# A change to a kernel

A Trainium2 kernel in Tile. Each change is traced through the code before it is run; then its result is given, and at the end why.

## The inputs

From the reference program:

~~~python
D_MODEL = 1024
BATCH = 1
SEQ = 1024
DEPTH = 2
GRID_W = 64
CTX_LEN = 256
N_MIXERS = 3
Q_BLOCK = 128
ROPE_THETA = 10000.0
LN_EPS = 1e-5
RMS_EPS = 1e-6
D_FF = 4 * D_MODEL
MLA_HEADS = 8
MLA_Q_RANK = 512
MLA_KV_RANK = 256
MLA_NOPE = 128
MLA_ROPE = 64
MLA_V = 128
NA_HEADS = 16
NA_HEAD_DIM = D_MODEL // NA_HEADS
NA_WIN_ROWS = 8
NA_WIN_COLS = 16
GQA_HEAD_DIM = 128
GQA_Q_HEADS = D_MODEL // GQA_HEAD_DIM
GQA_KV_HEADS = GQA_Q_HEADS // 4
GQA_GROUP = GQA_Q_HEADS // GQA_KV_HEADS
kernel_name = "hybrid_mla_na_gqa_dit_trunk"
_drawn_inputs = setup_inputs
def setup_inputs(seed: int = 0) -> dict:
    key = jax.random.key(seed)
    ks = iter(jax.random.split(key, 32))
    beta = (8.0 * DEPTH) ** -0.25
    n_a = len(range(0, DEPTH, N_MIXERS))
    n_b = len(range(1, DEPTH, N_MIXERS))
    n_c = len(range(2, DEPTH, N_MIXERS))
    D = D_MODEL
    def nrm(shape, s=1.0):
        return jax.random.normal(next(ks), shape, jnp.float32) * s
    def w(shape, fan_in, g=1.0):
        return nrm(shape, g * fan_in ** -0.5)
    def gain(shape):
        return 1.0 + nrm(shape, 0.05)
    return {
        "x": nrm((BATCH, SEQ, D)),
        "c": nrm((BATCH, D)),
        "ctx": nrm((BATCH, CTX_LEN, D)),
        "c_ctx": nrm((D,)),
        "ada_w": w((DEPTH, D, 6 * D), D),
        "ada_b": nrm((DEPTH, 6 * D), 0.02),
        "ln1_g": gain((DEPTH, D)),
        "ln1_b": nrm((DEPTH, D), 0.02),
        "ln2_g": gain((DEPTH, D)),
        "ln2_b": nrm((DEPTH, D), 0.02),
        "mlp_w1": w((DEPTH, D, D_FF), D),
        "mlp_w2": w((DEPTH, D_FF, D), D_FF, beta),
        "mla_w_dq": w((n_a, D, MLA_Q_RANK), D),
        "mla_q_norm": gain((n_a, MLA_Q_RANK)),
        "mla_w_uq": w((n_a, MLA_Q_RANK, MLA_HEADS * (MLA_NOPE + MLA_ROPE)), MLA_Q_RANK),
        "mla_w_dkv": w((n_a, D, MLA_KV_RANK + MLA_ROPE), D),
        "mla_kv_norm": gain((n_a, MLA_KV_RANK)),
        "mla_w_ukv": w((n_a, MLA_KV_RANK, MLA_HEADS * (MLA_NOPE + MLA_V)), MLA_KV_RANK),
        "mla_w_o": w((n_a, MLA_HEADS * MLA_V, D), MLA_HEADS * MLA_V, beta),
        "na_w_qkv": w((n_b, D, 3 * NA_HEADS * NA_HEAD_DIM), D),
        "na_b_qkv": nrm((n_b, 3 * NA_HEADS * NA_HEAD_DIM), 0.02),
        "na_rpb": nrm((n_b, NA_HEADS, 2 * NA_WIN_ROWS - 1, 2 * NA_WIN_COLS - 1), 0.1),
        "na_w_o": w((n_b, NA_HEADS * NA_HEAD_DIM, D), NA_HEADS * NA_HEAD_DIM, beta),
        "gqa_w_qkv": w((n_c, D, (GQA_Q_HEADS + 2 * GQA_KV_HEADS) * GQA_HEAD_DIM), D),
        "gqa_q_norm": gain((n_c, GQA_HEAD_DIM)),
        "gqa_k_norm": gain((n_c, GQA_HEAD_DIM)),
        "gqa_w_o": w((n_c, GQA_Q_HEADS * GQA_HEAD_DIM, D), GQA_Q_HEADS * GQA_HEAD_DIM, beta),
    }
def setup_inputs(seed=0):
    import zlib
    import numpy as np
    out = dict(_drawn_inputs(seed))
    spreads = {}
    factors = {'mla_w_dq': 2.907,
     'mla_q_norm': 8.0,
     'mla_w_uq': 2.906,
     'mla_kv_norm': 8.0,
     'na_b_qkv': 8.0,
     'na_rpb': 22.166}
    for name, (base, spread) in spreads.items():
        noise = np.random.default_rng([zlib.crc32(name.encode()), seed]).standard_normal(out[name].shape)
        drawn = base * np.exp(spread * noise) if base else spread * noise
        out[name] = __import__('jax').numpy.asarray(drawn.astype(out[name].dtype))
    for name, factor in factors.items():
        out[name] = (out[name] * factor).astype(out[name].dtype)
    return out
~~~

## The kernel

This version passes the check below. Parts that the changes do not touch are left out, as marked.

~~~python
import math
from contextlib import ExitStack
import numpy as np
import concourse.bass as bass
import concourse.tile as tile
from concourse import mybir
from concourse.masks import make_identity
F32 = mybir.dt.float32
F32R = mybir.dt.float32r
AF = mybir.ActivationFunctionType
ALU = mybir.AluOpType
AX = mybir.AxisListType.X
PSUM = bass.MemoryType.PSUM
DRAM = bass.MemoryType.DRAM
P = 128
D = 1024
KD = 8
NCTX = 256
NLAT = 1024
NTOK = NCTX + NLAT
GR = [(0, 256), (256, 512), (768, 512)]
ALPHA = math.sqrt(2.0)
LN_EPS = 1e-5
RMS_EPS = 1e-6
H0 = 8
SCALE0 = 192.0 ** -0.5
NFF = 32
NEG = -1e30
def grp_of(t):
    for g, (o, n) in enumerate(GR):
        if o <= t * P < o + n:
            return g, t * P - o
    raise ValueError(t)
class Trunk:
    def __init__(self, tc, ins, out):
        self.tc = tc
        self.nc = tc.nc
        self.a = ins
        self.out = out
    def f(self, ap):
        return ap.bitcast(F32)
    def split_ps(self, hi, lo, ps):
        nc = self.nc
        nc.scalar.copy(hi, ps)
        nc.vector.tensor_tensor(lo, ps, self.f(hi), op=ALU.subtract)
    def split_sb(self, hi, lo, src, hi_eng="act", lo_eng="pool"):
        nc = self.nc
        h = nc.scalar.copy(hi, src) if hi_eng == "act" else nc.vector.tensor_copy(hi, src)
        e = nc.gpsimd if lo_eng == "pool" else nc.vector
        return h, e.tensor_tensor(lo, src, self.f(hi), op=ALU.subtract)
    def mm3(self, out, ah, al, bh, bl, first, last, more=False):
        mm = self.nc.tensor.matmul
        mm(out, lhsT=ah, rhs=bh, start=first, stop=False, skip_group_check=more)
        mm(out, lhsT=ah, rhs=bl, start=False, stop=False, skip_group_check=more)
        return mm(out, lhsT=al, rhs=bh, start=False, stop=last, skip_group_check=more)
    def after(self, f, *ins):
        with ExitStack() as es:
            for i in ins:
                es.enter_context(self.tc.issue_after(i.ins))
            return f()
    def setup(self, es):
        nc, tc, a = self.nc, self.tc, self.a
        cp = es.enter_context(tc.tile_pool(name="const", bufs=1))
        self.cp = cp
        edge = es.enter_context(tc.tile_pool(name="edge", bufs=1, side="right"))
        nc.vector.memset(edge.tile([P, 56], F32, name="edge"), 0.0)
        self.dp = es.enter_context(tc.tile_pool(name="dram", bufs=1, space=DRAM))
        self.wp = es.enter_context(tc.tile_pool(name="wring", bufs=1))
        self.psp = es.enter_context(tc.tile_pool(name="psum", bufs=1, space=PSUM))
        cv = cp.tile([P, KD, 2], F32, name="cv")
        nc.scalar.dma_start(cv, a["cvec"])
        self.ident = cp.tile([P, P], F32, name="ident")
        make_identity(nc, self.ident)
        self.expo = cp.tile([P, 1], F32, name="expo")
        nc.vector.memset(self.expo, -0.5)
        self.sT = cp.tile([P, KD, 32], F32, name="sT")
        nc.vector.memset(self.sT, 0.0)
        e = cp.tile([P, KD, 2], F32, name="cve")
        nc.scalar.activation(e, cv, AF.Exp, scale=-1.0)
# ... lines 80 to 82 left out
        self.mc = [[cp.tile([P, 16, 2], F32, name=f"mc{l}{g}") for g in range(3)] for l in range(2)]
        self.hs = [[cp.tile([P, 2, KD], F32, name=f"hs{i}{v}") for v in range(2 if i != 2 else 1)] for i in range(3)]
        self.grow = [[self.dp.tile([2, D], F32, name=f"grow{l}{i}") for i in range(2)] for l in range(2)]
    def consts(self):
        nc, cp, a = self.nc, self.cp, self.a
        self.cols = cp.tile([P, 4, 2, KD], F32, name="cols")
        nc.sync.dma_start(self.cols, a["lncols"])
        self.bcol = cp.tile([P, 24], F32, name="bcol")
        nc.sync.dma_start(self.bcol, a["bqkv"])
        self.bqs = cp.tile([P, 8], F32, name="bqs")
        nc.vector.tensor_scalar(self.bqs, self.bcol[:, 0:8], 0.125, None, op0=ALU.mult)
    def bank(self, tag, name, shape=(P, 512)):
        return self.psp.tile(list(shape), F32, tag=tag, bufs=2 if tag == "t" else 3, name=name)
    def wload(self, src, shape, nm, hi_eng="act", lo_eng="pool"):
        raw = self.wp.tile(shape, F32, tag="raw", bufs=3, name=f"raw{nm}")
        self.nc.sync.dma_start(raw, src)
        h = self.wp.tile(shape, F32R, tag="wh", bufs=2, name=f"wh{nm}")
        lo = self.wp.tile(shape, F32R, tag="wl", bufs=2, name=f"wl{nm}")
        self.split_sb(h, lo, raw, hi_eng, lo_eng)
        return h, lo
    def mods(self, pool, l, g, early=None):
# ... lines 104 to 106 left out
        if first:
            bias = pool.tile([P, 2, 512], F32, tag="adab", bufs=1, name="adab00")
            nc.scalar.dma_start(bias[0:64], a["adab0"])
        def step(k, hv=0):
# ... lines 111 to 120 left out
            else:
                w = pool.tile([P, 2048], F32, tag="adaw", bufs=2, name=f"adaw{l}{g}{k}")
# ... lines 123 to 127 left out
        def fin(hv=0):
# ... lines 129 to 132 left out
            else:
                both = pool.tile([P, 2, 512], F32, tag="adab", bufs=1, name=f"adab{l}{g}")
# ... lines 135 to 168 left out
    def fold_cols(self, i):
        nc = self.nc
        gcol, bcol = self.cols[:, i, 0, :], self.cols[:, i, 1, :]
        l = 0 if i == 0 else 1
        if i == 1:
            sc, sh = self.mc[1][0][:, 8:16, :], self.mc[1][0][:, 0:8, :]
        else:
            sc, sh = self.mc[l][2][:, 0:8, :], self.mc[l][1][:, 8:16, :]
        for v, t in enumerate(self.hs[i]):
            nc.vector.tensor_tensor(t[:, 0, :], gcol, sc[:, :, v], op=ALU.mult)
            nc.vector.tensor_tensor(t[:, 1, :], bcol, sc[:, :, v], op=ALU.mult)
            nc.vector.tensor_tensor(t[:, 1, :], t[:, 1, :], sh[:, :, v], op=ALU.add)
    def rope(self, pool, out, src, t, nh):
# ... lines 182 to 185 left out
        t1 = pool.tile([P, nh, 64], F32, tag="rp1", bufs=2, name="rp1")
        t2 = pool.tile([P, nh, 64], F32, tag="rp2", bufs=2, name="rp2")
# ... lines 188 to 194 left out
    def rstd(self, out, in_, mul, eps):
        nc = self.nc
        nc.vector.tensor_scalar(out, in_, mul, eps, op0=ALU.mult, op1=ALU.add)
        nc.gpsimd.tensor_tensor(out, out, self.expo, op=ALU.pow)
    def p1(self, es):
        nc, tc, a = self.nc, self.tc, self.a
        ckp = es.enter_context(tc.tile_pool(name="ckp", bufs=1, side="right"))
        self.ck = [[ckp.tile([P, 3, n], F32R, name=f"ck{g}{b}") for b in range(2)] for g, (o, n) in enumerate(GR)]
        with ExitStack() as q:
            cqp = q.enter_context(tc.tile_pool(name="cqp", bufs=1, reuse_waits="tile"))
            self.rc = cqp.tile([P, 8, 64], F32, name="rc")
            self.rs = cqp.tile([P, 8, 64], F32, name="rs")
            qn = cqp.tile([P, 512], F32, name="qn")
            kn = cqp.tile([P, 256], F32, name="kn")
            ap = q.enter_context(tc.tile_pool(name="adap", bufs=1))
            def early(i, hv):
                if hv == 0:
                    return cqp.tile([P, 2, 2, 512], F32, tag=f"cq{1 + i // 2}{i % 2}", bufs=1, name=f"adawe{i}")
                return ap.tile([P, 2, 2, 512], F32, tag="adaw", bufs=2, name=f"adawf{i}")
# ... lines 214 to 216 left out
            self.cq = [[cqp.tile([P, 4, n], F32R, tag=f"cq{g}{b}", bufs=1, name=f"cq{g}{b}") for b in range(2)]
                       for g, (o, n) in enumerate(GR)]
            with ExitStack() as s:
                wp = s.enter_context(tc.tile_pool(name="wdq", bufs=1))
                xrs = []
                def load_x(sg):
                    xr = wp.tile([P, KD, 256], F32, tag="xr", bufs=2, name=f"xr{sg}")
                    nc.sync.dma_start(xr, a["xT"][sg])
                    xrs.append(xr)
                load_x(0)
                wq = []
                for k in range(KD):
                    w = self.wp.tile([P, 832], F32, tag="raw", bufs=3, name=f"wr{k}")
                    ld = nc.sync.dma_start(w, a["wdqkv"][k])
                    h = wp.tile([P, 832], F32R, name=f"wdh{k}")
                    lo = wp.tile([P, 832], F32R, name=f"wdl{k}")
# ... lines 233 to 237 left out
                def later():
                    nc.sync.dma_start(self.rc, a["ropec"])
                    nc.sync.dma_start(self.rs, a["ropes"])
                    nc.sync.dma_start(qn, a["qnorm"].partition_broadcast(P))
                    nc.sync.dma_start(kn, a["kvnorm"].partition_broadcast(P))
                    self.consts()
                self.after(later, ld)
                for sg in range(5):
# ... lines 246 to 253 left out
                    for k in range(KD):
                        nc.vector.tensor_scalar(xr[:, k, :], xr[:, k, :], self.mc[0][0][:, 8 + k, v:v + 1],
                                                self.mc[0][0][:, k, v:v + 1], op0=ALU.mult, op1=ALU.add)
                        h = wp.tile([P, 256], F32R, tag="hh", bufs=9, name=f"hh{sg}{k}")
                        lo = wp.tile([P, 256], F32R, tag="hl", bufs=9, name=f"hl{sg}{k}")
# ... lines 259 to 261 left out
                    for tt in range(2):
# ... lines 263 to 272 left out
                        cqn = wp.tile([P, 4, P], F32, tag="cqn", bufs=2, name=f"cqn{t}")
                        sq = cqn.rearrange("p a b -> p (a b)")
                        st = self.cp.tile([P, 4], F32, tag="st", bufs=3, name=f"st{t}")
# ... lines 276 to 282 left out
                        ckn = wp.tile([P, 384], F32, tag="ckn", bufs=2, name=f"ckn{t}")
# ... lines 284 to 288 left out
                        else:
                            kp = wp.tile([P, 1, 64], F32, tag="kp", bufs=1, name=f"kp{t}")
# ... lines 291 to 304 left out
    def p1b(self):
        nc, tc, a = self.nc, self.tc, self.a
        self.qd = [[self.dp.tile([P, 2, n], F32, name=f"qd{h}_{g}") for g, (o, n) in enumerate(GR)]
                   for h in range(H0)]
        self.qs = [[self.dp.tile([P, n], F32, name=f"qs{h}_{g}") for g, (o, n) in enumerate(GR)]
                   for h in range(H0)]
        with tc.tile_pool(name="p1b", bufs=1, reuse_waits="tile") as sp:
            def pe(hg):
                h, lo = self.wload(a["wuqp"][hg], [P, 4, 256], f"p{hg}")
                for g, (o, n) in enumerate(GR):
                    qr = []
                    for i in range(n // P):
# ... lines 317 to 322 left out
                        r = sp.tile([P, 4, 2, 64], F32, tag="qr", bufs=8, name=f"qr{hg}{t}")
                        if g == 0:
                            nc.scalar.copy(r[:, :, 0, :], pp.rearrange("p (a b) -> p a b", b=64))
                        else:
                            x = sp.tile([P, 4, 64], F32, tag="qx", bufs=2, name=f"qx{hg}{t}")
# ... lines 328 to 331 left out
                    for hh in range(4):
# ... lines 333 to 335 left out
                        st = sp.tile([P, 512], F32R, tag="qst", bufs=2, name=f"qst{hg}{g}{hh}")
# ... lines 337 to 341 left out
            def nope(pr):
                h, lo = self.wload(a["wuqn"][pr], [P, 4, 256], f"n{pr}")
                for h2 in range(2):
                    hs = slice(h2 * P, (h2 + 1) * P)
                    for g, (o, n) in enumerate(GR):
                        pp = self.bank("d", f"pn{pr}{h2}{g}")
                        ch, cl = self.cq[g]
                        for k in range(4):
                            self.mm3(pp[:, 0:n], h[:, k, hs], lo[:, k, hs], ch[:, k, :], cl[:, k, :], k == 0, k == 3)
                        st = sp.tile([P, 2, 512], F32R, tag="qn", bufs=3, name=f"qnn{pr}{h2}{g}")
                        self.split_ps(st[:, 0, 0:n], st[:, 1, 0:n], pp[:, 0:n])
                        nc.scalar.dma_start(self.qd[pr * 2 + h2][g], self.f(st[:, :, 0:n]))
# ... lines 354 to 359 left out
    def attn0(self):
        nc, tc, a = self.nc, self.tc, self.a
        self.od = [self.dp.tile([P, H0, 256], F32, name=f"od{i}") for i in range(5)]
        with ExitStack() as es:
            ap, v0, kp, qp, sp, v1 = (es.enter_context(tc.tile_pool(name=n, bufs=1, reuse_waits="tile"))
                                      for n in ("at0a", "at0v", "at0k", "at0q", "at0", "at0w"))
            def proj(pr):
                wh, wl = self.wload(a["wukv"][pr], [P, 2, 512], f"kv{pr}")
                ks, vs = [[None] * 3, [None] * 3], [None] * 10
                def key(h2, g):
                    n = GR[g][1]
                    hs = slice(h2 * P, (h2 + 1) * P)
                    kh = kp.tile([P, n], F32R, tag=f"kh{g}", bufs=2, name=f"kh{pr}{h2}{g}")
                    kl = kp.tile([P, n], F32R, tag=f"kl{g}", bufs=2, name=f"kl{pr}{h2}{g}")
                    pj = self.bank("u", f"pj{pr}{h2}{g}")
                    ch, cl = self.ck[g]
                    for k in range(2):
                        self.mm3(pj[:, 0:n], wh[:, k, hs], wl[:, k, hs], ch[:, k, :], cl[:, k, :], k == 0, k == 1)
                    self.split_ps(kh, kl, pj[:, 0:n])
                    ks[h2][g] = (kh, kl)
                def val(t):
                    g, off = grp_of(t)
                    vp = v1 if pr % 2 else v0
                    vh = vp.tile([P, 256], F32R, tag="vh", bufs=10, name=f"vh{pr}{t}")
                    vl = vp.tile([P, 256], F32R, tag="vl", bufs=10, name=f"vl{pr}{t}")
# ... lines 385 to 395 left out
            def load_q(h, g):
                n = GR[g][1]
                q = qp.tile([P, 2, 512], F32R, tag="q", bufs=4, name=f"q{h}{g}")
                nc.sync.dma_start(self.f(q[:, :, 0:n]), self.qd[h][g])
                s = qp.tile([P, 512], F32R, tag="qs", bufs=4, name=f"qs{h}{g}")
                nc.sync.dma_start(self.f(s[:, 0:n]), self.qs[h][g])
                return q, s
            def softmax(h, t, q, kt, gks):
# ... lines 404 to 406 left out
                st = sp.tile([P, 6], F32, tag="st", bufs=8, name=f"st{h}{t}")
                p = sp.tile([P, NTOK], F32, tag="p", bufs=5, name=f"p{h}{t}")
# ... lines 409 to 428 left out
            def pv(h, h2, pair, ps_, nb, vs):
                po = self.bank("u", f"po{h}{pair}", (P, 256))
                hs = slice(h2 * P, (h2 + 1) * P)
                for b in range(0, nb, 2):
# ... lines 433 to 437 left out
                    th = sp.tile([P, 2, 256], F32R, tag="th", bufs=6, name=f"th{h}{pair}{b}")
                    tl = sp.tile([P, 2, 256], F32R, tag="tl", bufs=6, name=f"tl{h}{pair}{b}")
# ... lines 440 to 443 left out
                o = sp.tile([P, 256], F32, tag="o", bufs=2, name=f"o{h}{pair}")
# ... lines 445 to 450 left out
            for h in range(H0):
# ... lines 452 to 463 left out
                for pair in range(5):
                    pl = [softmax(h, t, qs_[grp_of(t)[0]], ks[h2], [0] if pair == 0 else [0, 1, 2])
                          for t in (pair * 2, pair * 2 + 1)]
                    if pend is not None:
                        pv(*pend)
                    pend = (h, h2, pair, pl, 2 if pair == 0 else 10, vs)
                    want = total * (h2 * 5 + pair + 1) // 9
                    if h2 == 0 and pair == 3:
                        want = max(want, 3)
                    while todo and done < want:
                        self.after(todo.pop(0), self.mark)
                        done += 1
                    if h >= 1 and extra:
                        self.after(extra.pop(0), self.mark)
            pv(*pend)
    def bcast(self, pool, src, nm, tag=None):
        t = pool.tile([P, D], F32, tag=tag or nm, bufs=1, name=nm)
        self.nc.sync.dma_start(t, src.partition_broadcast(P))
        return t
    def normalise(self, pool, t, z, xh, halves=None, parts=1):
        nc = self.nc
        st = self.cp.tile([P, 2, 6], F32, tag="bn", bufs=2, name=f"bn{t}")
        for i in range(2):
            if halves is not None:
                halves(i)
            nc.vector.bn_stats(st[:, i, :], z[:, i * 512:(i + 1) * 512])
        mv = self.cp.tile([P, 4], F32, tag="mv", bufs=2, name=f"mv{t}")
# ... lines 491 to 493 left out
        for c in range(0, D, D // parts):
            nc.scalar.activation(xh[:, c:c + D // parts], z[:, c:c + D // parts], AF.Identity, scale=mv[:, 2:3],
                                 bias=mv[:, 3:4])
    def to_hT(self, pool, tag, xhs, pair, hs, nm):
        nc = self.nc
        g, off = grp_of(pair * 2)
        hT = self.hT_tiles(g, pair, nm)
        for k2 in range(KD // 2):
            pt = self.bank("t", f"ht{nm}{pair}{k2}", (P, 2, 256))
# ... lines 503 to 506 left out
            for c in range(2):
                k = k2 * 2 + c
                tmp = pool.tile([P, tag[1]], F32, tag=tag[0], bufs=3, name=f"htmp{nm}{pair}{k}")[:, 0:256]
                nc.scalar.activation(tmp, pt[:, c, :], AF.Identity, scale=hs[:, 0, k:k + 1], bias=hs[:, 1, k:k + 1])
                h, lo = hT[k]
                self.split_sb(h[:, off:off + 256], lo[:, off:off + 256], tmp, hi_eng="dve", lo_eng="pool" if k % 2 else "dve")
    def to_hF(self, xhs, pair, hs, nm):
        nc = self.nc
        g, off = grp_of(pair * 2)
        if g not in self.hf:
            self.hf[g] = self.hfp.tile([P, KD, GR[g][1]], F32, name=f"hf{nm}{g}")
        for k2 in range(KD // 2):
            pt = self.bank("t", f"ht{nm}{pair}{k2}", (P, 2, 256))
            for c in range(2):
                for i in range(2):
                    k = k2 * 2 + c
                    nc.tensor.transpose(pt[:, c, i * P:(i + 1) * P], xhs[i][:, k * P:(k + 1) * P], self.ident)
            for c in range(2):
                k = k2 * 2 + c
                nc.scalar.activation(self.hf[g][:, k, off:off + 256], pt[:, c, :], AF.Identity,
                                     scale=hs[:, 0, k:k + 1], bias=hs[:, 1, k:k + 1])
    def hT_tiles(self, g, pair, nm):
        n = GR[g][1]
        key = (nm, g)
        pool = self.hp0 if g == 0 else self.hp
        if key not in self.hT:
            self.hT[key] = [tuple(pool.tile([P, n], F32R, tag=f"hT{g}_{k}_{b}", bufs=1, name=f"hT{nm}{g}{k}{b}")
                                  for b in range(2)) for k in range(KD)]
        return self.hT[key]
    def wo(self, l, w_dram, resid, hsi, nm, pools=None):
        nc, tc, a = self.nc, self.tc, self.a
        pairs = list(range(5)) if l == 0 else list(range(1, 5))
        self.x1 = {}
        with ExitStack() as es:
            def pool(n):
                return es.enter_context(tc.tile_pool(name=f"{n}{l}", bufs=1, reuse_waits="tile"))
            wp, op, *gp = pools or (pool("wow"), pool("woo"))
            sp = pool("wo")
            gp = gp[0] if gp else sp
            w = []
            def load_w(k):
                wr = self.wp.tile([P, D], F32, tag="raw", bufs=3, name=f"wor{l}{k}")
                nc.sync.dma_start(wr, w_dram[k * P:(k + 1) * P, :])
                h = wp.tile([P, D], F32R, name=f"woh{l}{k}")
                lo = wp.tile([P, D], F32R, name=f"wol{l}{k}")
                self.split_sb(h, lo, wr, lo_eng="pool" if k % 2 else "dve")
                w.append((h, lo))
            def load_o(t):
                pair, i = divmod(t, 2)
                o = self.wp.tile([P, KD, P], F32, tag="raw", bufs=3, name=f"or{l}{t}")
                nc.sync.dma_start(o, self.od[pair][:, :, i * P:(i + 1) * P])
                oh = op.tile([P, KD, P], F32R, tag="oh", bufs=2, name=f"oh{l}{t}")
                ol = op.tile([P, KD, P], F32R, tag="ol", bufs=2, name=f"ol{l}{t}")
                self.split_sb(oh, ol, o, lo_eng="dve")
                return oh, ol
            gates, os_, xs_ = {}, {}, {}
            def load_x(t):
                tag, n = ("xr", 4) if l == 0 else (f"x{t // 2 % 2}", 2)
                x = sp.tile([P, D], F32, tag=tag, bufs=n, name=f"xr{l}{t}")
                nc.sync.dma_start(x, resid(t))
                if l == 1:
                    nc.gpsimd.tensor_tensor(x, x, lg, op=ALU.mult)
                    nc.vector.tensor_tensor(x, x, lb, op=ALU.add)
                return x
# ... lines 571 to 580 left out
            def mm(t, o, pys, k):
                for n in range(2):
                    ns = slice(n * 512, (n + 1) * 512)
                    self.mm3(pys[n], o[0][:, k, :], o[1][:, k, :], w[k][0][:, ns], w[k][1][:, ns],
                             k == 0, k == KD - 1)
            def banks(t):
                return [self.bank("ud"[n], f"py{l}{t}{n}") for n in range(2)]
            for pair in pairs:
# ... lines 589 to 592 left out
                for i in range(2):
# ... lines 594 to 601 left out
                    for n in range(2):
                        ns = slice(n * 512, (n + 1) * 512)
                        ty = sp.tile([P, 512], F32, tag="ty", bufs=1, name=f"ty{l}{t}{n}")
# ... lines 605 to 608 left out
                    self.x1[t] = self.dp.tile([P, D], F32, name=f"x1d{l}{t}")
# ... lines 610 to 613 left out
    def mlp(self, l, first, nm2, hpools=None):
        for _ in self.upg:
            pass
        first.close()
        self.down(l, nm2, hpools)
    def up(self, l, first, front, late):
        nc, tc, a = self.nc, self.tc, self.a
        A, B, T, raws = {}, {}, {}, {}
        NP = NFF // 2
        blk = {}
        plain = (0,) if l == 0 else (0, 1)
        early = dict(zip(("A11h", "A11l", "A12h") if l else ("S2h", "S2l", "S1h"), ("u0", "u1", "u2")))
        def blocks(g, names):
            for i, n in enumerate(names):
                blk[n] = self.hf[g][:, i % 2 * 4:i % 2 * 4 + 4]
        def opnd(p, n, tags=None):
            tags = tags or [early.get(n + b, n + b) for b in "hl"]
            A[n] = [(self.up_pool if t in "u0u1u2" else p).tile([P, 4, 512], F32R, tag=t, bufs=1, name=f"{n}{b}{l}")
                    for b, t in zip("hl", tags)]
        def split(n):
            for j in range(0, 4, 2):
                self.split_sb(A[n][0][:, j:j + 2], A[n][1][:, j:j + 2], blk[n][:, j:j + 2], lo_eng="dve")
        def comb(o, x, y, op):
            for j in range(0, 4, 2):
                nc.vector.tensor_tensor(blk[o][:, j:j + 2], blk[x][:, j:j + 2], blk[y][:, j:j + 2], op=op)
        def load(fp, i):
            f = 2 * fp + i
            r = self.wp.tile([P, KD, P], F32, tag="raw", bufs=3, name=f"w1r{l}{f}")
            nc.sync.dma_start(r, a["w1"][l, f])
            raws[fp, i] = r
        def pair(ring, fp, n):
            p, tags = (self.wp, ("wh", "wl")) if ring == "w" else (self.ws, ("th", "tl"))
            return [p.tile([P, KD, P], F32R, tag=t, bufs=2, name=f"{t}{l}{fp}{n}") for t in tags]
        def halves(fp, names, h, lo):
            for i, n in enumerate(names):
                B[fp, n] = (h[:, 4 * i:4 * i + 4], lo[:, 4 * i:4 * i + 4])
        def X(fp, ring="w", eng="pool"):
            h, lo = pair(ring, fp, "x")
            self.split_sb(h, lo, raws[fp, 0], lo_eng=eng)
            halves(fp, ("11", "21"), h, lo)
        def Y(fp, ring="w", eng="pool"):
            h, lo = pair(ring, fp, "y")
            s = slice(0, 8) if l == 0 or fp in plain else slice(4, 8)
            self.split_sb(h[:, s], lo[:, s], raws[fp, 1][:, s], lo_eng=eng)
            halves(fp, ("12", "22"), h, lo)
        def Ta(fp, eng="pool"):
            t = T[fp] = tp.tile([P, KD, P], F32, tag="ta", bufs=1, name=f"ta{l}{fp}")
            r0, r1 = raws[fp, 0], raws[fp, 1]
            nc.vector.tensor_tensor(t[:, 0:4], r1[:, 0:4], r0[:, 0:4], op=ALU.subtract)
            nc.vector.tensor_tensor(t[:, 4:8], r1[:, 4:8], t[:, 0:4], op=ALU.subtract)
            h, lo = pair("s", fp, "a")
            self.split_sb(h, lo, t, lo_eng=eng)
            halves(fp, ("T1", "T2"), h, lo)
        def Tb(fp, eng="pool"):
            t = T.pop(fp)
            r0, r1 = raws[fp, 0], raws[fp, 1]
            nc.vector.tensor_tensor(t[:, 0:4], r1[:, 4:8], r1[:, 0:4], op=ALU.subtract)
            nc.vector.tensor_tensor(t[:, 4:8], r0[:, 4:8], t[:, 4:8], op=ALU.subtract)
            h, lo = pair("s", fp, "b")
            self.split_sb(h, lo, t, lo_eng=eng)
            halves(fp, ("T3", "T4"), h, lo)
        def prod(ps, w, x, first, last):
            for k in range(4):
                self.mm3(ps, w[0][:, k, :], w[1][:, k, :], x[0][:, k, :], x[1][:, k, :],
                         first and k == 0, k == 3, not first)
        def put(u, f, g):
            self.put = nc.scalar.copy(u[:, 0], self.f(u[:, 1]))
            nc.vector.tensor_tensor(u[:, 1], self.f(u[:, 1]), self.f(u[:, 0]), op=ALU.subtract)
            nc.scalar.dma_start(self.ud[f][g], self.f(u))
        def out_tile(n, nm_):
            return ep.tile([P, 2, 512], F32R, tag="uhl", bufs=6, name=f"uhl{nm_}")[:, :, 0:n]
        def from_ps(ps, f, g, u, act=False):
            r = self.f(u[:, 1])
            nc.scalar.activation(r, ps, AF.Relu)
            if act:
                nc.scalar.activation(r, r, AF.Square)
            else:
                nc.vector.scalar_tensor_tensor(r, ps, 0.0, r, op0=ALU.max, op1=ALU.mult)
            put(u, f, g)
        def from_sb(ps, x, f, g, nm_):
            u = out_tile(512, nm_)
            r = self.f(u[:, 1])
            nc.vector.tensor_tensor(r, ps, x, op=ALU.add)
            nc.scalar.activation(r, r, AF.Relu)
            nc.scalar.activation(r, r, AF.Square)
            put(u, f, g)
        blocks(1, ("A11", "A12", "S2", "S4"))
        if l == 0:
            hc = [first.tile([P, KD, 256], F32R, name=f"hc{i}") for i in range(2)]
# ... lines 703 to 719 left out
        with ExitStack() as es:
            ap = es.enter_context(tc.tile_pool(name=f"ma{l}", bufs=1, reuse_waits="tile", side="right" if l else "left"))
            for n in (("px", "S3", "A21", "A22", "S2", "S1", "ev") if l else
                      ("S2", "S1h", "ev", "A21", "A22", "S1", "px")):
                if n == "px":
                    px = ap.tile([P, 512], F32, name=f"p1x{l}")
                elif n == "ev":
                    ev = [ap.tile([P, 4, 512], F32R, tag=t, bufs=1, name=f"ev{l}{t}") for t in ("S4h", "S4l")]
# ... lines 728 to 730 left out
            tp = es.enter_context(tc.tile_pool(name=f"mT{l}", bufs=1, reuse_waits="tile", side="right" if l else "left"))
# ... lines 732 to 739 left out
            def ev_tile(n):
                turn[0] += 1
                return ev[turn[0] % 4][:, :, 0:n]
            pts = {}
            def context(fp, n, u):
                f = 2 * fp + n
                if f not in pts:
                    b = self.bank("t", f"st{fp}", (P, 2, 256))
                    pts[2 * fp], pts[2 * fp + 1] = b[:, 0], b[:, 1]
                for k in range(KD):
                    w = B[fp, ("11", "12")[n] if k < 4 else ("21", "22")[n]]
                    self.mm3(pts[f], w[0][:, k % 4, :], w[1][:, k % 4, :], hc[0][:, k, :], hc[1][:, k, :],
                             k == 0, k == KD - 1)
                from_ps(pts[f], f, 0, u)
            turns = [0]
            def half(fp, n, x):
                q = self.bank("ud"[turns[0] % 2], f"pl{l}{fp}{n}{x}")
                turns[0] += 1
                for i in range(2):
                    prod(q, B[fp, ("11", "21", "12", "22")[2 * n + i]], A[f"A{x}{i + 1}"], i == 0, i == 1)
                from_ps(q, 2 * fp + n, x, ev_tile(512), True)
# ... lines 761 to 795 left out
            ep = es.enter_context(tc.tile_pool(name=f"me{l}", bufs=1, reuse_waits="tile"))
            def ctx(fp, n):
                if l == 0:
                    context(fp, n, out_tile(256, f"x{fp}{n}"))
            def x2(fp, eng="pool"):
                X(fp, eng=eng)
            for fp in range(len(plain), NP):
# ... lines 803 to 809 left out
                def step():
                    if todo:
                        todo.pop(0)()
                pa, pb, pc = (self.bank("ud"[fp % 2], f"s{x}{l}{fp}") for x in "abc")
                def sb(n):
                    return ep.tile([P, 512], F32, tag=n, bufs=1, name=f"{n}{l}{fp}")
# ... lines 816 to 846 left out
    def down(self, l, nm2, hpools):
# ... lines 848 to 851 left out
        with ExitStack() as es:
            def pool(n, st=es, **kw):
                return st.enter_context(tc.tile_pool(name=f"{n}{l}", bufs=1, reuse_waits="tile", **kw))
# ... lines 855 to 860 left out
            y = {t: yp.tile([P, D], F32, name=f"y{l}{t}") for p in (pairs[::-1] if l else pairs) for t in (2 * p, 2 * p + 1)}
            gates, aff = {}, []
            def gate(v):
                if v not in gates:
                    gates[v] = self.after(lambda: self.bcast(ep, self.grow[l][1][v], f"g2{l}{v}", f"row{v}"), self.loaded)
                return gates[v]
            def weights(bi, fs):
                ws = []
                for i, f in enumerate(fs):
                    wr = self.wp.tile([P, D], F32, tag="raw", bufs=3, name=f"w2r{l}{f}")
# ... lines 871 to 875 left out
                    h, lo = (p.tile([P, D], F32R, tag=t, bufs=n, name=f"w2{t}{l}{f}") for t in tags)
# ... lines 877 to 879 left out
            def residual(t):
                if not aff:
                    for n in ("ln1_g", "ln1_b"):
                        x = self.bcast(rp, a[n][l], f"{n}{l}", f"row{len(aff)}")
                        nc.vector.tensor_scalar(x, x, ALPHA, None, op0=ALU.mult)
                        aff.append(x)
                x = ep.tile([P, D], F32, tag="xr", bufs=2, name=f"xa{l}{t}")
                nc.sync.dma_start(x, self.x1[t])
                nc.gpsimd.tensor_tensor(x, x, aff[0], op=ALU.mult)
                nc.gpsimd.tensor_tensor(x, x, aff[1], op=ALU.add)
                self.x1[t] = self.dp.tile([P, D], F32, name=f"x1e{l}{t}")
                nc.scalar.dma_start(self.x1[t], x)
            def prep(t, v):
                x = ep.tile([P, D], F32, tag="xr", bufs=2, name=f"xq{l}{t}")
                nc.sync.dma_start(x, self.x1[t])
                nc.gpsimd.tensor_tensor(y[t], y[t], gate(v), op=ALU.mult)
                nc.vector.tensor_tensor(y[t], y[t], x, op=ALU.add)
            fin, ring = [], [0]
            rest = []
            def closing(t, product):
                if not fin:
                    for n in "gb":
                        fin.append(self.after(lambda: self.bcast(ep, a[f"ln2_{n}"][l], f"ln2{n}{l}", f"row{len(fin) + 1}"),
# ... lines 903 to 905 left out
                mv = self.cp.tile([P, 4], F32, tag="mv", bufs=2, name=f"mv{l}m{t}")
                st = self.cp.tile([P, 2, 6], F32, tag="bn", bufs=2, name=f"bn{l}m{t}")
                for n in range(2):
# ... lines 909 to 912 left out
                    else:
                        m = nc.vector.tensor_tensor_reduce(z[:, ns], py, z[:, ns], scale=1.0, scalar=0.0, op0=ALU.add,
                                                           op1=ALU.add, accum_out=st[:, n, 0:1])
                    if n == 0 and rest:
                        self.after(rest.pop(), m)
                hs = [slice(0, 512), slice(512, D)]
                if t == 9:
                    nc.vector.bn_aggr(mv[:, 0:2], st)
                    self.rstd(mv[:, 2:3], mv[:, 1:2], 1.0, LN_EPS)
                    for c in hs:
                        nc.vector.scalar_tensor_tensor(z[:, c], z[:, c], mv[:, 0:1], fin[0][:, c],
                                                       op0=ALU.subtract, op1=ALU.mult)
                    for c in hs:
                        nc.vector.scalar_tensor_tensor(z[:, c], z[:, c], mv[:, 2:3], fin[1][:, c],
                                                       op0=ALU.mult, op1=ALU.add)
# ... lines 928 to 930 left out
                sq = ep.tile([P, D], F32, tag="sq", bufs=1, name=f"sq{t}")
                nc.scalar.activation(sq, z, AF.Square, bias=mv[:, 0:1], accum_out=mv[:, 1:2])
                def second():
                    x, o = hs
                    self.rstd(mv[:, 2:3], mv[:, 1:2], 1.0 / D, LN_EPS)
                    nc.vector.scalar_tensor_tensor(z[:, x], z[:, x], mv[:, 0:1], fin[0][:, x], op0=ALU.add, op1=ALU.mult)
                    nc.vector.tensor_tensor(mv[:, 3:4], mv[:, 0:1], mv[:, 2:3], op=ALU.mult)
                    nc.scalar.activation(z[:, o], z[:, o], AF.Identity, scale=mv[:, 2:3], bias=mv[:, 3:4])
                    nc.vector.scalar_tensor_tensor(z[:, x], z[:, x], mv[:, 2:3], fin[1][:, x], op0=ALU.mult, op1=ALU.add)
                    nc.gpsimd.tensor_tensor(z[:, o], z[:, o], fin[0][:, o], op=ALU.mult)
                    nc.gpsimd.tensor_tensor(z[:, o], z[:, o], fin[1][:, o], op=ALU.add)
                    nc.scalar.dma_start(dst, z)
                rest.append(second)
            def load(bi, fs, p):
                g, off = grp_of(2 * p)
                u = self.up_pool.tile([P, 4, 2, 256], F32R, tag=f"u{ring[0] % 3}", bufs=1, name=f"ub{l}{bi}{p}")
                ring[0] += 1
                for i, f in enumerate(fs):
                    self.loaded = nc.sync.dma_start(self.f(u[:, i]), self.ud[f][g][:, :, off:off + 256])
                return u
            def products(bi, t, i, u, w2, n):
                ns = slice(n * 512, (n + 1) * 512)
                sl = slice(i * P, (i + 1) * P)
                py = self.bank("ud"[n], f"py{l}{bi}{t}{n}")
                for c, (wh, wl) in enumerate(w2):
                    self.mm3(py, u[:, c, 0, sl], u[:, c, 1, sl], wh[:, ns], wl[:, ns], c == 0, c == len(w2) - 1)
                return py, ns
# ... lines 958 to 965 left out
            for bi, fs in enumerate(blocks):
# ... lines 967 to 972 left out
                for p in pairs:
                    v = 1 if p == 0 else 0
                    u = us.pop(p) if p in us else load(bi, fs, p)
                    for i in range(2):
                        t = 2 * p + i
                        if final and l == 1:
                            closing(t, lambda n: products(bi, t, i, u, w2, n))
                            continue
                        if final:
                            pys = [products(bi, t, i, u, w2, n) for n in range(2)]
                            def half(n, t=t, pys=pys):
                                py, ns = pys[n]
                                ty = ep.tile([P, 512], F32, tag="r", bufs=2, name=f"ty{l}{t}{n}")
                                nc.vector.tensor_tensor(ty, py, gates[v][:, ns], op=ALU.mult)
                                nc.gpsimd.tensor_tensor(y[t][:, ns], y[t][:, ns], ty, op=ALU.add)
                            self.normalise(ep, f"{l}m{t}", y[t], y[t], half)
                            if t >= 2:
                                self.x2[t] = self.dp.tile([P, D], F32, name=f"x2d{t}")
                                nc.scalar.dma_start(self.x2[t], y[t])
                            if i == 1:
                                self.to_hT(ep, ("htmp", 256), [y[t - 1], y[t]], p, self.hs[1][v], nm2)
                            continue
                        for n in range(2):
# ... lines 996 to 1000 left out
                        if bi == len(blocks) - 2:
                            prep(t, v)
                    if nw is None and not final:
                        nw = self.after(lambda: weights(bi + 1, blocks[bi + 1]), self.put)
                    if 1 <= bi < len(blocks) - 2 and order:
                        self.after(lambda: residual(order.pop(0)), self.loaded, self.mark)
                w2 = nw
    def attn1(self, nm, last):
        nc, tc, a = self.nc, self.tc, self.a
        self.od = [None] + [self.dp.tile([P, KD, 256], F32, name=f"oe{i}") for i in range(1, 5)]
        hf = (slice(0, 64), slice(64, 128))
        with ExitStack() as es:
            sp, qp, k1, k0, v0, v1 = (es.enter_context(tc.tile_pool(name=n, bufs=1, reuse_waits="tile"))
                                      for n in ("at1", "at1q", "at1k", "at1j", "at1v", "at1w"))
            kp, vp = (k0, k1), (v0, v1)
            def project(p):
                ws, qS = {}, {}
                kS = kp[p % 2].tile([P, 2, NTOK], F32R, tag="kS", bufs=1, name=f"kS{p}")
                vS = vp[p % 2].tile([P, 10, 2, P], F32R, tag="vS", bufs=1, name=f"vS{p}")
                def mm(s, g):
                    n = GR[g][1]
                    if s not in ws:
                        ws[s] = self.wload(a["nqkv"][s, p], [P, KD, P], f"n{p}{s}")
                    pj = self.bank("u", f"nj{p}{s}{g}")
                    hT = self.hT[(nm, g)]
                    wh, wl = ws[s]
                    for k in range(KD):
                        if k in (2, 4, 6):
                            yield
                        self.mm3(pj[:, 0:n], wh[:, k, :], wl[:, k, :], hT[k][0], hT[k][1], k == 0, k == KD - 1)
                    tmp = sp.tile([P, 512], F32, tag="jt", bufs=2, name=f"njt{p}{s}{g}")
                    scale, bias = (0.125, self.bqs[:, p:p + 1]) if s == 0 else (1.0, self.bcol[:, s * 8 + p:s * 8 + p + 1])
                    def put(o, d):
                        nc.scalar.activation(o, pj[d, 0:n], AF.Identity, scale=scale, bias=bias[d, :])
                    put(tmp[:, 0:n], slice(0, P))
                    return tmp[:, 0:n], put
                def query(g):
                    x, put = yield from mm(0, g)
                    q = qp.tile([P, 2, 2, 512], F32R, tag="qS", bufs=3, name=f"qS{p}{g}")
                    for b in range(2):
                        d, e = hf[b], hf[1 - b]
                        put(q[d, b, 0, :], d)
                    for b in range(2):
                        d, e = hf[b], hf[1 - b]
                        nc.gpsimd.tensor_tensor(q[d, b, 1, :], x[d, :], self.f(q[d, b, 0, :]), op=ALU.subtract)
                        nc.scalar.copy(q[e, b, 1, :], self.f(q[d, b, 0, :]))
                        nc.vector.tensor_copy(q[e, b, 0, :], self.f(q[d, b, 1, :]))
                    qS[g] = q
                def key(g):
                    o, n = GR[g]
                    x, put = yield from mm(1, g)
                    for b in range(2):
                        put(kS[hf[b], b, o:o + n], hf[b])
                    for b in range(2):
                        d, e = hf[b], hf[1 - b]
                        nc.gpsimd.tensor_tensor(kS[e, b, o:o + n], x[d, :], self.f(kS[d, b, o:o + n]),
                                                op=ALU.subtract)
                def val(g):
                    o, n = GR[g]
                    x, _ = yield from mm(2, g)
                    pt = self.bank("t", f"nvt{p}{g}", (P, 4, P))
                    m = n // P
                    for i in range(m):
                        nc.tensor.transpose(pt[:, i, :], x[:, i * P:(i + 1) * P], self.ident)
                    src = pt[:, 0:m, :].rearrange("p t (h d) -> p t h d", h=2)
                    t0 = o // P
                    vh = vS[:, t0:t0 + m, :, 0:64]
                    nc.scalar.copy(vh, src)
                    nc.vector.tensor_tensor(vS[:, t0:t0 + m, :, 64:128], src, self.f(vh), op=ALU.subtract)
                early = [(key, 0), (key, 1), (query, 1), (key, 2), (val, 0)]
                late = [(val, 1), (val, 2)]
                def pieces(order):
                    for f, g in order:
                        yield from f(g)
                        yield
                return (qS, kS, vS), pieces(early), (pieces(late), pieces([(query, 2)]))
            def load_bias(p, b):
                gm = sp.tile([P, 896], F32, tag="gm", bufs=2, name=f"gm{p}{b}")
                nc.sync.dma_start(gm, a["rpbx"][p * 2 + b])
                return gm
            def lat(j):
                return list(range(max(j - 1, 0), min(j + 1, 7) + 1))
            def slot(i, j):
                return (i - (0 if j < 4 else 3)) * 2 + j % 4
            def softmax(p, b, j, qS, kS, sc, i, gm):
                q = qS[1 + j // 4]
                ql = slice((j % 4) * P, (j % 4 + 1) * P)
                ks = lat(j)
                nl = len(ks) * P
                o = NCTX + ks[0] * P
                mm = nc.tensor.matmul
                st = sp.tile([P, 6], F32, tag="st", bufs=8, name=f"nst{p}{b}{j}")
                pp = sp.tile([P, 640], F32, tag="pp", bufs=4, name=f"pp{p}{b}{j}")
# ... lines 1094 to 1097 left out
                go = 384 if j == 0 else (640 if j == 7 else 0)
                nc.vector.tensor_tensor_reduce(pp[:, 256:256 + nl], sl[:, 0:nl], gm[:, go:go + nl], scale=1.0,
                                               scalar=-3e38, op0=ALU.add, op1=ALU.max, accum_out=st[:, 0:1])
                nc.vector.tensor_scalar(pp[:, 0:256], sc[:, i, :], 1.0, None, op0=ALU.mult, op1=ALU.max,
                                        accum_out=st[:, 1:2])
                nc.vector.tensor_reduce(st[:, 2:3], st[:, 0:2], axis=AX, op=ALU.max, negate=True)
                n = 256 + nl
                nc.scalar.activation(pp[:, 0:n], pp[:, 0:n], AF.Exp, bias=st[:, 2:3], accum_out=st[:, 3:4])
                nc.vector.reciprocal(st[:, 4:5], st[:, 3:4])
                if p == 7 and j % 2:
                    nc.gpsimd.tensor_tensor(pp[:, 0:n], pp[:, 0:n], st[:, 4:5].broadcast_to([P, n]), op=ALU.mult)
                else:
                    nc.vector.tensor_scalar(pp[:, 0:n], pp[:, 0:n], st[:, 4:5], None, op0=ALU.mult)
                return pp
            def scores(p, half, b, pi, cur, gm):
                qS, kS, vS = cur
                sc = self.bank("d", f"sc{p}{half}{b}{pi}", (P, 2, 256))
                return [softmax(p, b, half * 4 + pi * 2 + i, qS, kS, sc, i, gm) for i in range(2)]
            acc = {}
            def fill():
                def step():
                    while todo and next(todo[0], 0) == 0:
                        todo.pop(0)
                self.after(step, self.mark)
            def transposes(p, half, b, pi, pps):
                nm_ = f"{p}{half}{b}"
                if pi == 0:
                    acc["tc"] = [sp.tile([P, 2, 512], F32R, tag=f"tc{x}", bufs=1, name=f"tc{nm_}{x}")
                                 for x in range(2)]
                    acc["tl"] = [sp.tile([P, 12, P], F32R, tag=f"tl{x}", bufs=1, name=f"tl{nm_}{x}")
# ... lines 1128 to 1148 left out
            def values(p, half, b, cur, ot):
# ... lines 1150 to 1167 left out
                to = sp.tile([P, 512], F32, tag="jt", bufs=2, name=f"nto{nm_}")
# ... lines 1169 to 1173 left out
            def drain():
                for _ in todo.pop(0):
                    pass
# ... lines 1177 to 1180 left out
            def finish(p, half, b, pi, pps, cur, late):
                transposes(p, half, b, pi, pps)
                if pi == 1:
                    if half == 0 and b == 0 and todo and todo[0] is late[0]:
                        drain()
                    if b == 0:
                        ots[half] = sp.tile([P, 512], F32, tag="ot", bufs=1, name=f"not{p}{half}")
                    values(p, half, b, cur, ots[half])
# ... lines 1189 to 1212 left out
    def run(self, es):
# ... lines 1214 to 1218 left out
        def pool(st, name, **kw):
            return st.enter_context(tc.tile_pool(name=name, bufs=1, reuse_waits="tile", **kw))
        self.hT = {}
        h, w = ExitStack(), ExitStack()
        def hpools():
            self.hp = pool(h, "hT", side="right")
            self.hp0 = pool(h, "hT0", side="right")
        def front(l):
            self.ud = [[self.dp.tile([P, 2, n], F32, name=f"ud{l}_{f}_{g}") for g, (o, n) in enumerate(GR)]
                       for f in range(NFF)]
            st, m, f = ExitStack(), ExitStack(), ExitStack()
            first = pool(m, "mA0", side="right") if l == 0 else None
            def late():
                self.ws = pool(st, f"ws{l}")
                self.up_pool = pool(st, f"mu{l}")
# ... lines 1234 to 1244 left out
        def last():
            h.close()
            box.extend(pool(w, n, side="right") for n in ("wow1", "woo1", "wog1"))
# ... lines 1248 to 1253 left out
def layout(i):
# ... lines 1255 to 1294 left out
    def index(kts, j):
        kr = np.tile(qr, len(kts))
        kc = np.concatenate([8 * kt + qc for kt in kts])
        cc = 8 * j + qc
        cs = np.clip(cc - 8, 0, 48)
        ok = (kr[None] >= rs[:, None]) & (kr[None] < rs[:, None] + 8)
        ok &= (kc[None] >= cs[:, None]) & (kc[None] < cs[:, None] + 16)
        dr = kr[None] - qr[:, None] + 7
        dc = np.clip(kc[None] - cc[:, None] + 15, 0, 30)
        return np.where(ok, dr * 31 + dc, 15 * 31)
# ... lines 1305 to 1308 left out
def kernel(**inputs):
# ... lines 1310 to 1314 left out
    aps = {k: nc.dram_tensor("in_" + k, v.shape, F32, kind="ExternalInput").ap() for k, v in arrays.items()}
    out = nc.dram_tensor("out_0", (NLAT, D), F32, kind="ExternalOutput").ap()
# ... lines 1317 to 1324 left out
~~~

## The check

Each version is built for the chip and then run in the instruction-level simulator with its race detector on. The run must end, and the outputs must be finite and agree with the reference within bounds. A version can fail by a data race, a semaphore race, a deadlock, NaN or inf, wrong values, a read of memory that it has not written, or a refusal by the build. The simulator fills memory that was never written with NaN and refuses most reads of bytes that still belong to an earlier tile. Tile gives a tile its slot at its first write; tiles of one tag take their slots in the order in which the code first writes them, while other ready work may be reordered; a deadlock over slots is found when the kernel is built.

## Change 1, to the kernel above

~~~diff
--- before.py
+++ after.py
@@ -1019,8 +1019,9 @@
                 vS = vp[p % 2].tile([P, 10, 2, P], F32R, tag="vS", bufs=1, name=f"vS{p}")
                 def mm(s, g):
                     n = GR[g][1]
-                    if s not in ws:
-                        ws[s] = self.wload(a["nqkv"][s, p], [P, KD, P], f"n{p}{s}")
+                    again = p == 0 and (s, g) == (2, 2)
+                    if s not in ws or again:
+                        ws[s] = self.wload(a["nqkv"][s, p], [P, KD, P], f"n{p}{s}{int(again)}")
                     pj = self.bank("u", f"nj{p}{s}{g}")
                     hT = self.hT[(nm, g)]
                     wh, wl = ws[s]
@@ -1031,6 +1032,9 @@
                     tmp = sp.tile([P, 512], F32, tag="jt", bufs=2, name=f"njt{p}{s}{g}")
                     scale, bias = (0.125, self.bqs[:, p:p + 1]) if s == 0 else (1.0, self.bcol[:, s * 8 + p:s * 8 + p + 1])
                     def put(o, d):
+                        if p == 0:
+                            nc.vector.tensor_copy(o, tmp[d, 0:n])
+                            return
                         nc.scalar.activation(o, pj[d, 0:n], AF.Identity, scale=scale, bias=bias[d, :])
                     put(tmp[:, 0:n], slice(0, P))
                     return tmp[:, 0:n], put
@@ -1069,6 +1073,9 @@
                     nc.vector.tensor_tensor(vS[:, t0:t0 + m, :, 64:128], src, self.f(vh), op=ALU.subtract)
                 early = [(key, 0), (key, 1), (query, 1), (key, 2), (val, 0)]
                 late = [(val, 1), (val, 2)]
+                if p == 0:
+                    early = [(val, 0), (val, 1), (key, 0), (key, 1), (query, 1), (key, 2)]
+                    late = [(val, 2)]
                 def pieces(order):
                     for f, g in order:
                         yield from f(g)
~~~

### Trace

1. The diff, hunk by hunk.
- Hunk 1: in `mm`, the weights of `s == 2` are loaded a second time for `p == 0`, `g == 2`; touches tags `raw` (3 slots), `wh`, `wl` (2 slots each) in pool `wring`; tile names gain a suffix.
- Hunk 2: for `p == 0`, `put` becomes a VectorE copy from `tmp[d, 0:n]` to `o` and returns; touches tag `jt` (2 slots, `[P, 512]` F32), PSUM tile `pj` (tag `u`, 3 slots), `q` (tag `qS`), `kS`, and the operands `scale` and `bias`.
- Hunk 3: for `p == 0`, the order becomes val 0, val 1, key 0, key 1, query 1, key 2, then val 2, then query 2.

2. Hunk 2, the calls of `put`. There are three call sites. In `mm`: `put(tmp[:, 0:n], slice(0, P))`. In `query`: `put(q[d, b, 0, :], d)`. In `key`: `put(kS[hf[b], b, o:o + n], hf[b])`. The new branch tests only `p == 0`; it does not look at `o`. All three sites take it for the first head pair.

3. Who writes `tmp` before its first read? The tile is made by `tmp = sp.tile([P, 512], F32, tag="jt", bufs=2, name=f"njt{p}{s}{g}")`. The next lines form `scale, bias` (no instruction), define `put`, and call it on `tmp`. Before the change that call issued `nc.scalar.activation(o, pj[d, 0:n], AF.Identity, scale=scale, bias=bias[d, :])`, the only printed writer of `tmp`. After the change, with `p == 0`, it issues `nc.vector.tensor_copy(tmp[:, 0:n], tmp[0:128, 0:n])` and returns before the activation. `mm` is printed whole, and no other line in it writes `tmp`.

4. By hand, first trip: `early[0]` is `(val, 0)`, so `mm(2, 0)`, `n = 256`. Eight `mm3` calls, 24 matmuls, fill `pj[:, 0:256]` of `nj020`. Then `njt020` is created, and its first access is a copy reading 128 partitions × 256 fp32, 1024 bytes a partition, from itself. The input of that instruction is read before any write under that name. The slot holds either never-written bytes or bytes of an earlier tile; pool `at1` has `reuse_waits="tile"` and opens after `down(0, ...)`, whose pools occupied SBUF earlier. Which tile owned those bytes depends on `run` and on the allocator, left out.

5. Middle and last trips for `p == 0`: `njt021` (n = 512), `njt010` (256), `njt011`, `njt001`, `njt012`, `njt022`, `njt002` (512 each). Every one starts with the same self-copy. From the third `jt` tile on, the two slots certainly hold the bytes of an earlier `jt` tile. For `p` = 1 to 7 the activation still runs and `tmp` is written first.

6. The waits removed with the activation. For `p == 0` nothing reads `pj`: eight PSUM tiles of tag `u` are written by TensorE and never evacuated. Their release depends on the matmuls alone, so the ring of 3 turns without a cycle. The projected values and the bias never reach `vS`, `kS` or `qS` for heads 0 and 1, so the result is wrong even if the read were let through.

7. Are the new operands legal? The self-copy is SBUF to SBUF, F32, same address in and out, start partition 0: an exact overlap, not a partial one. The copies into `q[d, b, 0, :]` and `kS[hf[b], b, o:o + n]` write F32R from F32 on VectorE with input and output starting on the same partition, 0 or 64, one SBUF input each, so no two-input quadrant hang; `split_sb` with `hi_eng="dve"` issues this form in `to_hT`. Shapes match: 64 × 512 and 64 × n.

8. Hunks 1 and 3, can the 2-slot `wh`/`wl` ring lock? Loads in order: W2 (`n020`, slot A), W1 (`n010`, slot B), W0 (`n000`) needs A, whose readers are val 0 and val 1, both traced earlier, since `again` gives val 2 its own copy. W2 again (`n021`) needs B, whose last reader is key 2, the end of `early`. W0 stays in A until query 2; loads for `p == 1` then use what frees. How `early` of `p == 1` interleaves with query 2 of `p == 0` is in lines 1177 to 1212, mostly left out. The printed lines show no cycle inside `p == 0`. Names `n020`, `n021` are distinct.

9. Space: no new tag and no larger shape, so nothing grows.

10. Weighing. The read of `njt020` before any write is certain on every schedule and is the first faulty instruction of `attn1`; NaN or wrong values in `vS`, `kS`, `qS` come only downstream of it. A build refusal for a tile whose first access reads itself is possible but rests on no printed line, and the instruction also counts as the first write. A slot deadlock across `p == 0` and `p == 1` is unshown. The forecast is a stop at the self-copy, as a read of memory not written under that tile.

Verdict before the run: it reads memory that it has not written, or goes out of bounds (chance of passing: 2 in 100).

### Result

The version read memory that it had not written, or went out of bounds.

~~~text
RuntimeError: Attempt to read data for sbuf tensor njt020_15978 (id: 1858) accessed memory that's potentially conflicting with
  - w2th028_14852 (line 876, 
~~~

## Trying a fix

Steps 3 and 4 hold: njt020 (id 1858) is read by its own first copy, over bytes of w2th028, a tile of down(0), line 876; the message is cut there. The fill must read pj with scale and bias; later puts may keep the VectorE copy.

~~~diff
--- before.py
+++ after.py
@@ -1037,5 +1037,5 @@
                             return
                         nc.scalar.activation(o, pj[d, 0:n], AF.Identity, scale=scale, bias=bias[d, :])
-                    put(tmp[:, 0:n], slice(0, P))
+                    nc.scalar.activation(tmp[:, 0:n], pj[:, 0:n], AF.Identity, scale=scale, bias=bias)
                     return tmp[:, 0:n], put
                 def query(g):
~~~

The activation writes all of tmp[:, 0:n] before any copy, transpose or subtraction reads it, and pj is evacuated with the bias again. The copies into qS and kS then round the same fp32 values to F32R. No tile is added. The reordered loads n020, n010, n000, n021 fit the two wh and wl slots, since each reuse waits only on earlier uses. The remaining risk is the left-out scheduling of todo around late, which likely only consumes generators. Chance of passing: 92 in 100.

The patched version passed the check.

The pass confirms that filling `tmp` from `pj` suffices with the second weight load, the reordering and the VectorE copies into `qS` and `kS` kept; the patched version was not run on a chip. The patch cures the fault and gives up only the first-fill copy, which had no source. No run tested the reordering or the extra load alone. The forecast's remark on `todo` and `late` was a guess at left-out lines.

## Why change 1 failed

The rule comes from the check: most reads of bytes that still belong to an earlier tile are refused, this copy's among them, and a tile's slot can hold such bytes, or bytes never written, until the tile itself is written. In the kernel before the change, the call `put(tmp[:, 0:n], slice(0, P))` took its input from `pj`, which the matmuls had filled, so `tmp` was written before `query`, `key` and `val` read it.

A chip would be harmed too, by the code: for `p == 0` nothing reads `pj`, so stale SBUF bytes enter `kS`, `vS` and `qS` in place of the projections.

The trace in hindsight. Steps 2 to 4 decided it: the branch ignores `o`, the activation was the only writer of `tmp`, and `njt020` is the first tile hit. Step 5's sentence on the two slots holds for the tile that last owned them, not for every value in them: `njt020` is 512 columns wide but is accessed in only 256 of them, 1024 of 2048 bytes, so the rest of its slot keeps older content. The first result shows that the build accepted the self-copy and found no slot deadlock, which step 8 had left open on left-out lines; the patched version passes with the same order and loads. The unread `pj` of step 6 is the same fault, and the patched version reads it again.

To carry over. When a branch is added inside a helper such as `put` that has several call sites, list every call and substitute its arguments: if the new source tile is also the destination of one call, that call no longer fills it, and some other write must come before its first read.
